# A change to a kernel

A Trainium2 kernel in Tile. Each change is traced through the code before it is run; then its result is given, and at the end why.

## The inputs

From the reference program:

~~~python
D_MODEL = 1024
BATCH = 1
SEQ = 256
DEPTH = 1
D_MIX = D_MODEL
D_CONV = D_MIX // 2
CONV_GROUPS = 8
D_GLA = D_MIX - D_CONV
GLA_HEADS = 4
HEAD_V = D_GLA // GLA_HEADS
HEAD_K = HEAD_V // 2
D_GLA_K = GLA_HEADS * HEAD_K
GATE_RANK = 16
GATE_NORMALIZER = 16.0
CHUNK = 64
D_FF = 2816
CONV_WIDTH = 3
EPS = 1e-6
SPLIT_SIZES = (D_CONV, D_CONV, D_CONV,
               D_GLA_K, D_GLA_K, D_GLA, D_GLA,
               GATE_RANK, GATE_RANK)
D_IN = sum(SPLIT_SIZES)
QBLK = 128
P_DIM = 256
MLA_HEADS = 8
Q_LORA = 256
KV_LORA = 128
NOPE_D = 64
ROPE_D = 32
V_D = 64
ROPE_THETA = 10000.0
ML_HEADS = 4
ML_HD = 128
ML_W = ML_HEADS * ML_HD
CONV_K = 4
MIX_W = MLA_HEADS * V_D + ML_W
IN_W = Q_LORA + KV_LORA + ROPE_D + ML_W + ML_W + ML_HEADS + ML_HEADS
N_GROUPS = 4
EXPERTS_PER_GROUP = 8
N_EXPERTS = N_GROUPS * EXPERTS_PER_GROUP
TOP_K = 2
D_EXPERT = 256
MOE_BLK = 128
_drawn_inputs = setup_inputs
def setup_inputs(seed=0):
    out = dict(first_inputs(seed))
    for name, value in second_inputs(seed + 1).items():
        if name != "x":
            out[name + "_2"] = value
    return out
def setup_inputs(seed=0):
    import zlib
    import numpy as np
    out = dict(_drawn_inputs(seed))
    spreads = {}
    factors = {'gate_bias_fwd': 2.871,
     'gate_bias_bwd': 2.804,
     'q_norm_g_2': 8.0,
     'kv_norm_g_2': 7.984,
     'conv_b_2': 3.882,
     'b_igate_2': 64.0,
     'mh_norm_g_2': 13.791,
     'ml_skip_2': 24.863,
     'b_router_group_2': 64.0,
     'b_router_expert_2': 42.057,
     'norm_ple_g_2': 64.0,
     'norm_ffn_g_2': 6.189}
    for name, (base, spread) in spreads.items():
        noise = np.random.default_rng([zlib.crc32(name.encode()), seed]).standard_normal(out[name].shape)
        drawn = base * np.exp(spread * noise) if base else spread * noise
        out[name] = jnp.asarray(drawn.astype(out[name].dtype))
    for name, factor in factors.items():
        out[name] = (out[name] * factor).astype(out[name].dtype)
    return out
~~~

## The kernel

This version passes the check below. Parts that the changes do not touch are left out, as marked.

~~~python
import math
from contextlib import ExitStack
import numpy as np
import concourse.bass as bass
import concourse.tile as tile
from concourse import mybir
FT = mybir.dt.float32
FR = mybir.dt.float32r
BF = mybir.dt.bfloat16
I32 = mybir.dt.int32
U32 = mybir.dt.uint32
AF = mybir.ActivationFunctionType
OP = mybir.AluOpType
AX = mybir.AxisListType
PSUM = bass.MemoryType.PSUM
T = 256
D = 1024
KT = 8
FF = 22
EPS = 1e-6
LAG = 2
COLS = {}
def _col_layout():
    at = 0
    for name, n in (("g_mix", 8), ("g_mix_post", 8), ("g_ffn", 8), ("g_ffn_post", 8), ("conv_a", 12),
                    ("gate_bias", 4), ("head_norm", 1), ("conv_ffn", 132), ("g_mix2", 8), ("g_q", 2),
                    ("g_kv", 1), ("conv_w", 16), ("conv_b", 4), ("mh_norm", 4), ("ml_skip", 4),
                    ("g_moe", 8), ("g_ple", 8), ("gate_if", 2), ("rope", 4), ("slot", 16)):
        COLS[name] = (at, n)
        at += n
    return at
NCOL = _col_layout()
class Act:
    SETS = {AF.Exp: "natural_log_exp_and_others", AF.Ln: "natural_log_exp_and_others", AF.Silu: "silu_and_others",
            AF.Tanh: "silu_and_others", AF.Sin: "silu_and_others"}
    def __init__(self, tc):
        self.tc, self.eng = tc, tc.nc.scalar
        self.dma_start = self.eng.dma_start
        self.now, self.users, self.load, self.block = None, [], None, None
    def order(self, later, earlier):
        self.tc.add_manual_dep(later, earlier.name, mybir.DependencyInfo(mybir.DependencyClass.NoSync,
                                                                         mybir.DependencyReason.DATA), reason="table set")
    def table(self, name):
        b = self.tc.nc.cur_bb
        if b is not self.block:
            self.block, self.users, self.load = b, [], None
        if name != self.now:
            ld = self.eng.preload_act_table_set(name).ins
            for u in self.users:
                self.order(ld, u)
            self.now, self.users, self.load = name, [], ld
    def activation(self, out, in_, func, **kw):
        name = self.SETS.get(func)
        if name:
            self.table(name)
        i = self.eng.activation(out, in_, func, **kw)
        if name:
            if self.load is not None:
                self.order(i.ins, self.load)
            self.users.append(i.ins)
        return i
class Kern:
    def __init__(self, ctx, tc, I, out, dump=None):
        self.ctx, self.tc, self.I, self.out, self.dump = ctx, tc, I, out, dump
        self.nc = tc.nc
        self.V, self.A, self.PE, self.SP, self.G = self.nc.vector, Act(tc), self.nc.tensor, self.nc.sync, self.nc.gpsimd
    def col(self, name, i=0, rows=slice(None)):
        at, n = COLS[name]
        return self.cols[rows, at + i:at + i + 1]
    def copy_r(self, out, in_, scale=1.0):
        self.A.activation(out, in_, AF.Copy, scale=scale)
    def split(self, hl, src, scale=None):
        if scale is None:
            self.A.activation(hl[:, 0], src, AF.Copy)
            self.V.tensor_tensor(hl[:, 1], src, hl[:, 0].bitcast(FT), op=OP.subtract)
        else:
            self.A.activation(hl[:, 0], src, AF.Copy, scale=scale)
            self.V.scalar_tensor_tensor(hl[:, 1], src, scale, hl[:, 0].bitcast(FT), op0=OP.mult, op1=OP.subtract)
    def mm3(self, ps, wH, wL, xH, xL, first, last):
        mm = self.PE.matmul
        mm(ps, wH, xH, start=first, stop=False, skip_group_check=True)
        mm(ps, wH, xL, start=False, stop=False, skip_group_check=True)
        mm(ps, wL, xH, start=False, stop=last, skip_group_check=True)
    def mm(self, ps, lhsT, rhs, first=True, last=True):
        self.PE.matmul(ps, lhsT, rhs, start=first, stop=last, skip_group_check=True)
    def rsqrt(self, out, src):
        self.A.activation(out, src, AF.Ln, bias=self.epsc[:, 0:1])
        self.A.activation(out, out, AF.Exp, scale=-0.5)
    def acc(self, name="acc"):
        return self.pp.tile([128, 512], FT, name=name, tag="acc", bufs=4)
    def bank(self, name="mm"):
        return self.pp.tile([128, 512], FT, name=name, tag="mm", bufs=4)
    def stream_init(self, raw, hl):
        self.raw_bufs, self.hl_bufs = raw, hl
        self.pages, self.where = [], []
        self.n_load = self.n_prep = self.n_take = 0
        self.raw_t, self.hl_t = {}, {}
    def stream_add(self, dram, n_units):
        for u in range(n_units):
            if u % 2 == 0:
                self.pages.append((dram[u // 2], min(2, n_units - u)))
            self.where.append((len(self.pages) - 1, u % 2))
    def _load(self):
        j = self.n_load
        if j < len(self.pages):
            src, n = self.pages[j]
            t = self.wring.tile([128, 2048], FT, name="raw", tag="raw", bufs=self.raw_bufs)
            self.SP.dma_start(t[:, 0:n * 1024], src[:, 0:n * 1024])
            self.raw_t[j] = t
            self.n_load += 1
    def _prep(self):
# ... lines 112 to 115 left out
        hl = self.wring.tile([128, 2, 1024], FR, name="hl", tag="hl", bufs=self.hl_bufs)
# ... lines 117 to 119 left out
        if i == self.pages[pg][1] - 1:
            del self.raw_t[pg]
            while self.n_load < min(len(self.pages), pg + 1 + self.raw_bufs):
                self._load()
    def take(self):
        u = self.n_take
        while self.n_prep <= u:
            self._prep()
        self.n_take += 1
        return self.hl_t.pop(u)
    def pump(self):
        while self.n_prep < min(self.n_take + self.hl_bufs - 1, len(self.where)):
            self._prep()
    def strips(self, extra=None, bank=None):
        bank = bank or self.bank
        ps = [bank(), bank()]
        for j in range(4):
            w = self.take().rearrange("p a (k n) -> p a k n", k=2)
            for k in range(2):
# ... lines 139 to 141 left out
                for s in range(4):
                    ms = slice(s * 128, (s + 1) * 128)
                    self.mm3(ps[s // 2][:, (s % 2) * T:(s % 2 + 1) * T], w[:, 0, k, ms], w[:, 1, k, ms],
                             self.xH[:, kt], self.xL[:, kt], kt == 0 and s % 2 == 0, kt == KT - 1)
            self.pump()
        return [p.rearrange("p (a t) -> p a t", a=2) for p in ps]
    def rows_product(self, acc, hls, acts, first, last):
        for b in range(4):
            for i, (hl, a) in enumerate(zip(hls, acts)):
                for s in range(2):
                    ms = slice((2 * b + s) * 128, (2 * b + s + 1) * 128)
                    self.mm3(acc[b][:, s * T:(s + 1) * T], hl[:, 0, ms], hl[:, 1, ms], a[:, 0], a[:, 1],
                             first and i == 0 and s == 0, last and i == len(hls) - 1)
    def run(self):
        tc, nc, ctx = self.tc, self.nc, self.ctx
        self.const = ctx.enter_context(tc.tile_pool(name="const", bufs=1))
        self.pp = ctx.enter_context(tc.tile_pool(name="psum", bufs=1, space=PSUM))
        self.wring_cm = tc.tile_pool(name="wring", bufs=1, side="right")
# ... lines 160 to 165 left out
        self.lp = ctx.enter_context(tc.tile_pool(name="long", bufs=1, reuse_waits="tile"))
        with tc.tile_pool(name="b1", bufs=1) as self.b1:
            bm_cm = tc.tile_pool(name="bm", bufs=1)
# ... lines 169 to 178 left out
    def consts(self):
        nc, V, A, G = self.nc, self.V, self.A, self.G
        c = self.const
        jp = self.bm.tile([128, 128], I32, name="jp")
        G.iota(jp, pattern=[[1, 128]], base=0, channel_multiplier=-1)
        self.ident = c.tile([128, 128], FT, name="ident")
        V.tensor_scalar(self.ident, jp, 0, None, op0=OP.is_equal)
        self.ident1 = self.bm.tile([128, 128], FT, name="ident1")
        V.tensor_scalar(self.ident1, self.ident, 1.0, None, op0=OP.add)
        self.upper = c.tile([128, 128], I32, name="upper")
        V.tensor_scalar(self.upper, jp, 0, None, op0=OP.is_gt)
        self.ones = c.tile([128, 128], FT, name="ones")
        G.memset(self.ones, 1.0)
        self.onesh = c.tile([128, 128], FT, name="onesh")
        G.memset(self.onesh, 1.0 / 128)
    def mixer(self, bm_cm):
        nc, V, A, G, PE, SP = self.nc, self.V, self.A, self.G, self.PE, self.SP
        I, b1, c, bm = self.I, self.b1, self.const, self.bm
        mm, mm3, col = self.mm, self.mm3, self.col
        self.cols = c.tile([128, NCOL], FT, name="cols")
        xT = self.xT = c.tile([128, KT, T], FT, name="xT", tag="c8")
        lr_raw = bm.tile([128, KT, 32], FT, name="lr_raw")
        gup = bm.tile([128, 512], FT, name="gup")
# ... lines 202 to 210 left out
        self.onesD = c.tile([128, 128], FT, name="onesD")
        G.memset(self.onesD, 1.0 / D)
        self.epsc = c.tile([128, 2], FT, name="epsc")
        G.memset(self.epsc[:, 0:1], EPS)
        G.memset(self.epsc[:, 1:2], 1.0)
        xHL = self.lp.tile([128, 2, KT, T], FR, name="xHL", tag="hlA")
        sq = b1.tile([128, KT, T], FT, name="sq", tag="w8", bufs=3)
        lrw = bm.tile([128, 2, KT, 32], FR, name="lrw")
# ... lines 219 to 231 left out
        rb = bm.tile([128, T], FT, name="rb")
        rb2 = bm.tile([128, T], FT, name="rb2")
        rb_b2 = rb[:, None, :].to_broadcast([128, 2, T])
        rb2_b2 = rb2[:, None, :].to_broadcast([128, 2, T])
        lrT = bm.tile([128, T], FT, name="lrT")
        V.memset(lrT, 0.0)
        p_lr = self.acc()
        def lr(kt):
            mm3(p_lr[0:32, 0:T], lrw[:, 0, kt], lrw[:, 1, kt], xH[:, kt], xL[:, kt], kt == 0, kt == KT - 1)
# ... lines 241 to 249 left out
        q = bm.tile([128, 2, T], FT, name="q")
        k = bm.tile([128, 2, T], FT, name="k")
# ... lines 252 to 254 left out
        mn = bm.tile([128, 4, T], FT, name="mn", tag="g4", bufs=6)
        e = bm.tile([128, 4, T], FT, name="e", tag="g4", bufs=6)
        cum = bm.tile([128, 4, 2, 128], FT, name="cum", tag="g4", bufs=6)
        cm = bm.tile([128, 4, 2, 128], FT, name="cm", tag="g4", bufs=6)
        ep = bm.tile([128, 4, T], FT, name="ep", tag="g4", bufs=6)
        en = bm.tile([128, 4, T], FT, name="en", tag="g4", bufs=6)
        fac = bm.tile([128, 4], FT, name="fac")
        qd = bm.tile([128, 2, 2, T], FT, name="qd", tag="m4", bufs=5)
        kd = bm.tile([128, 2, 2, T], FT, name="kd", tag="m4", bufs=5)
        for s in range(4):
            src = ppre[s // 2][:, (s % 2) * T:(s % 2 + 1) * T]
            A.activation(e[:, s], src, AF.Abs, bias=col("gate_bias", s))
            V.tensor_scalar(mn[:, s], src, col("gate_bias", s), 0.0, op0=OP.add, op1=OP.min)
        A.activation(e, e, AF.Exp, scale=-1.0)
        A.activation(e, e, AF.Ln, bias=self.epsc[:, 1:2])
# ... lines 270 to 301 left out
        rcol = bm.tile([128, 2], FT, name="rcol")
        v = bm.tile([128, 2, 512], FT, name="v", tag="m4", bufs=5)
# ... lines 304 to 307 left out
        at = bm.tile([128, 2, 2, 2, 128], FT, name="at")
# ... lines 309 to 320 left out
        ktok = bm.tile([128, 4, 128], FT, name="ktok")
# ... lines 322 to 328 left out
        sgo = bm.tile([128, 4, T], FT, name="sgo", tag="m4", bufs=5)
        for g, pg in enumerate(self.strips()):
            V.tensor_tensor(sgo[:, 2 * g:2 * g + 2], pg, rb_b2, op=OP.mult)
        st = bm.tile([128, 4, T], FT, name="st", tag="m4", bufs=5)
# ... lines 333 to 345 left out
        yHL = self.lp.tile([128, 2, KT, T], FR, name="yHL", tag="hlB")
        cvt = lambda n: bm.tile([128, 2, T], FT, name=n, tag="cv", bufs=5)
        def conv_out(i0, u, pb):
            a = cvt("ca")
            for i in range(2):
                A.activation(a[:, i], u[:, i], AF.Copy, scale=col("conv_a", 4 + i0 + i))
                V.scalar_tensor_tensor(a[:, i, 1:], u[:, i, :-1], col("conv_a", i0 + i), a[:, i, 1:], op0=OP.mult,
                                       op1=OP.add)
                V.scalar_tensor_tensor(a[:, i, :-1], u[:, i, 1:], col("conv_a", 8 + i0 + i), a[:, i, :-1], op0=OP.mult,
                                       op1=OP.add)
            V.tensor_tensor(a, a, rb_b2, op=OP.mult)
            V.tensor_tensor(a, pb, a, op=OP.mult)
            self.split(yHL[:, :, i0:i0 + 2], a)
# ... lines 359 to 364 left out
        osq = bm.tile([128, 4, T], FT, name="osq", tag="g4", bufs=6)
        ro = bm.tile([128, 4, T], FT, name="ro", tag="g4", bufs=6)
        ob = bm.tile([128, 4, T], FT, name="ob", tag="g4", bufs=6)
# ... lines 368 to 398 left out
        xHL = self.lp.tile([128, 2, KT, T], FR, name="xHL2", tag="hlA")
# ... lines 400 to 403 left out
    def boundary(self, acc, xT, g_post, g_next, xHL):
        V, A, b1, mm, col = self.V, self.A, self.b1, self.mm, self.col
        sq = b1.tile([128, KT, T], FT, name="sqy", tag="w8", bufs=3)
        y = b1.tile([128, KT, T], FT, name="yg", tag="w8", bufs=3)
# ... lines 408 to 415 left out
        r = b1.tile([128, T], FT, name="rp", tag="rp", bufs=2)
        self.rsqrt(r, ps[:, 0:T])
        rb = r[:, None].to_broadcast([128, 2, T])
        self.sq = b1.tile([128, KT, T], FT, name="sqx", tag="w8", bufs=3)
# ... lines 420 to 427 left out
    def norm_factor(self, out):
        ps = self.bank()
        for kt in range(KT):
            self.mm(ps[:, 0:T], self.onesD, self.sq[:, kt], kt == 0, kt == KT - 1)
        self.rsqrt(out, ps[:, 0:T])
    def feed_forward(self):
        V, A, b1, mm, col, tc = self.V, self.A, self.b1, self.mm, self.col, self.tc
        ff_cm = tc.tile_pool(name="ff", bufs=1, reuse_waits="tile")
        ff = ff_cm.__enter__()
        self.b2c_cm = tc.tile_pool(name="b2c", bufs=1, side="right", reuse_waits="tile")
        self.b2c = self.b2c_cm.__enter__()
        r2 = b1.tile([128, T], FT, name="rn", tag="rp", bufs=2)
        acc = [self.acc() for _ in range(4)]
        NG = FF // 2
        aHL = {}
        for n in range(NG + 1):
            if n < NG:
# ... lines 445 to 448 left out
                u = ff.tile([128, 4, T], FT, name="fu", tag="fu", bufs=2)
                w = ff.tile([128, 4, T], FT, name="fw", tag="fw", bufs=2)
# ... lines 451 to 463 left out
                aHL[n] = ff.tile([128, 2, 2, T], FR, name="aHL", tag="aHL", bufs=3)
                self.split(aHL[n], u[:, 2:4])
            if n:
                a = aHL.pop(n - 1)
                if n == NG:
                    self.rows_product(acc, [self.take(), self.take()], [a[:, :, 0], a[:, :, 1]], False, True)
                    self.pump()
                else:
                    for j in range(2):
                        self.rows_product(acc, [self.take()], [a[:, :, j]], n == 1 and j == 0, False)
                        self.pump()
            if n == 2:
# ... lines 476 to 478 left out
        self.r3 = self.b2c.tile([128, T], FT, name="r3")
        self.x2T = self.xT
        xHL = self.lp.tile([128, 2, KT, T], FR, name="x2HL", tag="hlA")
# ... lines 482 to 485 left out
    def bcast_rows(self, ap, n, rows=128):
        return bass.AP(tensor=ap.tensor, offset=ap.offset, ap=[[0, rows], [1, n]])
    def consts2(self, ff):
        V, A, G, SP, c, b2c, I, col = self.V, self.A, self.G, self.SP, self.const, self.b2c, self.I, self.col
        self.w_m = b2c.tile([128, 3, 4, 128], FT, name="w_m")
        SP.dma_start(self.w_m, I["w_m"])
        self.wr = c.tile([128, KT, 36], FT, name="wr")
        SP.dma_start(self.wr, I["w_r"])
        self.br = c.tile([128, 36], FT, name="br")
        SP.dma_start(self.br, self.bcast_rows(I["b_r"], 36))
        at = COLS["g_moe"][0]
        V.tensor_tensor(self.wr, self.wr, self.cols[:, at:at + KT, None].to_broadcast([128, KT, 36]), op=OP.mult)
        r = slice(64, 128)
        pi_ = ff.tile([128, T], I32, name="pos_i", tag="cv", bufs=3)
        G.dma_start(pi_[r], self.bcast_rows(I["pos"], T, 64))
        cs = self.cs = b2c.tile([128, T], FT, name="cs")
        G.memset(cs[0:64], 1.0)
        ang = ff.tile([128, T], FT, name="ang", tag="cv", bufs=3)
        kk = ff.tile([128, T], FT, name="kk", tag="cv", bufs=3)
# ... lines 505 to 509 left out
        for cc in (6.28125, 0.0019350051879882812, 3.0199159795074593e-07):
            V.scalar_tensor_tensor(ang[r], kk[r], -cc, ang[r], op0=OP.mult, op1=OP.add)
        V.tensor_scalar(ang[r], ang[r], col("rope", 2, r), 3.1415925, op0=OP.add, op1=OP.min)
        V.tensor_scalar(ang[r], ang[r], -3.1415925, None, op0=OP.max)
        A.activation(cs[r], ang[r], AF.Sin)
        V.tensor_scalar(cs[r], cs[r], col("rope", 3, r), None, op0=OP.mult)
        tri = self.tri = b2c.tile([128, 384], FT, name="tri")
# ... lines 517 to 520 left out
        sel = self.sel = b2c.tile([128, 4, 128], FT, name="sel")
# ... lines 522 to 524 left out
        rep = self.rep = b2c.tile([128, 64], FT, name="rep")
# ... lines 526 to 528 left out
        mrow = self.mrow = b2c.tile([128, 128], BF, name="mrow")
        mcol = self.mcol = b2c.tile([128, 2, 512], BF, name="mcol")
# ... lines 531 to 535 left out
        self.rows = b2c.tile([128, 3, T], FT, name="rows")
        G.memset(self.rows, 0.0)
    def block2(self):
        tc, nc, c = self.tc, self.nc, self.const
        V, A, G, PE, SP, I = self.V, self.A, self.G, self.PE, self.SP, self.I
        mm, mm3, col = self.mm, self.mm3, self.col
        lp = self.lp
        b2_cm = tc.tile_pool(name="b2", bufs=1, reuse_waits="tile")
# ... lines 544 to 547 left out
        rr = b2.tile([128, 2, T], FT, name="rr")
        cHL = b2.tile([128, 2, 3, T], FR, name="cHL")
        fz, iz, fe, bb, ur = [b2.tile([128, T], FT, name=n, tag="k1", bufs=5) for n in ("fz", "iz", "fe", "bb", "ur")]
        pHL = b2.tile([128, 2, 2, T], FR, name="pHL")
        xm = b2.tile([128, 4, T + 3], FT, name="xm")
        qT = b2.tile([128, 8, T], FT, name="qT")
        kT = b2.tile([128, 8, T], FT, name="kT")
        first_p = [b2.tile([128, 512], FT, name="p", tag="p", bufs=5)]
        first_pt = [b2.tile([128, 384], FT, name="pt", tag="pt", bufs=3)]
        va = b2.tile([128, 2, 512], FT, name="va")
        first_mx = [b2.tile([128, 2, 4], FT, name="mx", tag="mx", bufs=6)]
        pmi, pcq = self.strips()
        self.norm_factor(r3)
        cc = b2.tile([128, 3, T], FT, name="cc", tag="a4", bufs=2)
        csq = b2.tile([128, 3, T], FT, name="csq", tag="a4", bufs=2)
# ... lines 563 to 584 left out
        V.tensor_tensor(ur[64:128], ur[64:128], cs[64:128], op=OP.mult)
        V.tensor_scalar(fz[g], fz[g], col("gate_if", 1, g), 0.0, op0=OP.add, op1=OP.min)
        V.tensor_tensor_scan(out=bb[g], data0=fz[g], data1=fe[g], initial=0.0, op0=OP.add, op1=OP.subtract)
        V.scalar_tensor_tensor(rows[g, 0], iz[g], col("gate_if", 0, g), bb[g], op0=OP.add, op1=OP.subtract)
# ... lines 589 to 595 left out
        xc = b2.tile([128, 4, T], FT, name="xc")
        sz = b2.tile([128, 4, T], FT, name="sz")
# ... lines 598 to 635 left out
        yHL = lp.tile([128, 2, KT, T], FR, name="yHL2", tag="hlA")
        SC = 1.0 / math.sqrt(96)
        def soft(t, h0):
            n = 4 if t == 0 else 2
            ks = 128 * (t + 1)
            ps = self.bank()
# ... lines 642 to 645 left out
            mx = first_mx.pop() if first_mx else b2.tile([128, 2, 4], FT, name="mx", tag="mx", bufs=6)
            V.tensor_reduce(mx[:, 0, 0:n], pv, axis=AX.X, op=OP.max)
            V.tensor_scalar(mx[:, 0, 0:n], mx[:, 0, 0:n], -SC, None, op0=OP.mult)
            p = first_p.pop() if first_p else b2.tile([128, 512], FT, name="p", tag="p", bufs=5)
# ... lines 650 to 655 left out
        def attend(hp, p0, p1):
            po = self.acc()
            for s in range(2):
# ... lines 659 to 663 left out
                pt = first_pt.pop() if first_pt else b2.tile([128, 384], FT, name="pt", tag="pt", bufs=3)
                if s:
                    A.activation(pt, ps[:, 0:384], AF.Copy)
                else:
                    V.tensor_copy(pt, ps[:, 0:384])
                r = slice(64 * s, 64 * s + 64)
# ... lines 670 to 673 left out
        mq = b2.tile([128, 4, T], FT, name="mq", tag="a4", bufs=2)
        mk = b2.tile([128, 4, T], FT, name="mk", tag="a4", bufs=2)
        mv = b2.tile([128, 2, 4, 129], FT, name="mv")
        G.memset(mv[:, :, :, 128:129], 1.0)
        def ml_qk():
            for n, dst in ((0, mq), (1, mk)):
                for h in range(4):
                    if h % 2 == 0:
                        ps = self.bank()
                    mm(ps[:, (h % 2) * T:(h % 2 + 1) * T], w_m[:, n, h], xc[:, h])
                    if h % 2:
                        A.activation(dst[:, h - 1:h + 1], ps.rearrange("p (a t) -> p a t", a=2), AF.Copy)
            for h in range(4):
                V.tensor_scalar(xc[:, h], xc[:, h], col("ml_skip", h), None, op0=OP.mult)
        gc = b2.tile([128, 2, 2, 4], FT, name="gc")
        def ml_v():
            for t in range(2):
                ps = self.bank()
                for h in range(4):
                    mm(ps[:, h * 128:(h + 1) * 128], xm[:, h, 3 + t * 128:3 + (t + 1) * 128], w_m[:, 2, h])
                A.activation(mv[:, t, :, 0:128], ps.rearrange("p (h e) -> p h e", h=4), AF.Copy)
            pco = self.bank()
            for n, r in ((0, 0), (1, 2)):
                for t in range(2):
                    PE.transpose(pco[:, (2 * n + t) * 128:(2 * n + t + 1) * 128], rows[:, r, t * 128:(t + 1) * 128],
                                 self.ident)
            V.tensor_copy(gc.rearrange("p n t h -> p (n t) h"), pco.rearrange("p (a k) -> p a k", a=4)[:, :, 32:36])
        ams = {}
        def ml_scores(h):
# ... lines 703 to 707 left out
            w = b2.tile([128, 384], FT, name="mw", tag="mw", bufs=2)
# ... lines 709 to 712 left out
            am = ams[h] = b2.tile([128, 384], FT, name="am", tag="am", bufs=3)
            V.scalar_tensor_tensor(am, ps[:, 0:384], 128.0 ** -0.5, w, op0=OP.mult, op1=OP.mult)
        def ml_out(hp):
            pn = [self.bank(), self.bank()]
            dn = b2.tile([128, 4], FT, name="dn", tag="dn", bufs=2)
            st = b2.tile([128, 4, 6], FT, name="bst", tag="bst", bufs=2)
            mv_ = b2.tile([128, 4, 2], FT, name="bmv", tag="bmv", bufs=2)
            vr = b2.tile([128, 4], FT, name="vr", tag="vr", bufs=2)
            hn = b2.tile([128, 2, 2, 128], FT, name="hn", tag="hn", bufs=2)
            for t in range(2):
                for i in range(2):
                    h = 2 * hp + i
                    am = ams[h]
                    parts = [(am[:, 0:128], 0)] if t == 0 else [(am[:, 128:T], 0), (am[:, T:384], 1)]
                    for j, (a, s) in enumerate(parts):
                        mm(pn[t][:, i * 129:(i + 1) * 129], a, mv[:, s, h], j == 0, j == len(parts) - 1)
# ... lines 729 to 752 left out
            o = b2.tile([128, 2, T], FT, name="mo", tag="mo")
# ... lines 754 to 776 left out
        p3 = soft(0, 4)
        attend(1, p0, p2)
        p4, p5 = soft(1, 4), soft(1, 6)
        ml_v()
        ml_scores(0)
        attend(2, p3, p4)
        ml_scores(1)
        attend(3, p3, p5)
        ml_out(0)
        ml_scores(2)
        ml_scores(3)
        ml_out(1)
        b2_cm.__exit__(None, None, None)
        self.ring = self.ctx.enter_context(tc.tile_pool(name="ring", bufs=1, reuse_waits="tile"))
        self.load_pages(1 + self.NR)
        acc = [[self.acc() for n in range(2)] for t in range(2)]
        for t in range(2):
            for kt in range(KT):
                mm(acc[t][kt // 4][:, (kt % 4) * 128:(kt % 4 + 1) * 128], x2T[:, kt, t * 128:(t + 1) * 128], self.ident,
                   kt % 4 == 0, False)
        for kts in [(kt,) for kt in range(5)] + [(5, 6, 7)]:
            hls = [self.take() for _ in kts]
            for t in range(2):
                ts = slice(t * 128, (t + 1) * 128)
                for n in range(2):
                    ns = slice(n * 512, (n + 1) * 512)
                    for hl, kt in zip(hls, kts):
                        mm3(acc[t][n], yHL[:, 0, kt, ts], yHL[:, 1, kt, ts], hl[:, 0, ns], hl[:, 1, ns], False,
                            kt == KT - 1)
            self.pump()
        self.x3_ps = acc
        self.b2c_cm.__exit__(None, None, None)
        self.wring_cm.__exit__(None, None, None)
        if self.dump == "x3":
            x3 = c.tile([128, 2, D], FT, name="x3", tag="c8")
            for t in range(2):
                for n in range(2):
                    V.tensor_copy(x3[:, t, n * 512:(n + 1) * 512], acc[t][n])
            SP.dma_start(self.out, x3)
            return
        self.moe()
    NR, NX = 11, 4
    def page_init(self):
        self.n_page = 0
        self.page2 = self.lp.tile([128, 2, 2048], FT, name="pg2", tag="hlB")
        self.pl = self.page2[:, 0].rearrange("p (t n) -> p t n", t=2)
        self.pT = self.page2[:, 0, 1536:].rearrange("p (k t) -> p k t", k=2)
        self.SP.dma_start(self.pT, self.I["pT"])
        self.todo = [(2 * g + e, j) for g in range(16) for j in range(3) for e in range(2)]
        self.epages = {}
    def page(self, src, dt=FT):
        j = self.n_page % (2 + self.NR + self.NX)
        self.n_page += 1
        if j == 0:
            if dt != FT:
                return self.page(src, dt)
            t = self.page2[:, 1]
        elif j < 1 + self.NR:
            t = self.ring.tile([128, 2048], dt, name="pg", tag=f"pg{j}")
        elif j < 1 + self.NR + self.NX:
            t = self.mp.tile([128, 2048], dt, name="px", tag=f"px{j}")
        else:
            t = self.const.tile([128, 2048], dt, name="pc", tag="c8")
        if src is not None:
            self.SP.dma_start(t, src)
        return t
    def load_pages(self, n):
        while self.todo and self.n_page < n:
            e, j = self.todo.pop(0)
            self.epages[e, j] = self.page(self.I["we"][3 * e + j])
    def rsqrt_col(self, pool, out, x, n):
        V = self.V
        yi = pool.tile([128, n], I32, name="rs_i", tag="rs_i", bufs=2)
        t = pool.tile([128, n], FT, name="rs_t", tag="rs_t", bufs=2)
        V.tensor_scalar(yi, x.bitcast(I32), 1, None, op0=OP.logical_shift_right)
        V.tensor_scalar(yi, yi, -1, 0x5f3759df, op0=OP.mult, op1=OP.add)
        y = yi.bitcast(FT)
        for i in range(3):
            V.tensor_tensor(t, y, y, op=OP.mult)
            V.scalar_tensor_tensor(t, t, -0.5, x, op0=OP.mult, op1=OP.mult)
            V.scalar_tensor_tensor(out, t, 1.5, y, op0=OP.add, op1=OP.mult)
            y = out
    def moe(self):
        tc, nc, c, lp = self.tc, self.nc, self.const, self.lp
        V, A, G, PE, SP, I = self.V, self.A, self.G, self.PE, self.SP, self.I
        mm, mm3, col = self.mm, self.mm3, self.col
        ctx = self.ctx
        mp = self.mp = ctx.enter_context(tc.tile_pool(name="moe", bufs=1, side="right", reuse_waits="tile"))
        pages, load_pages = self.epages, self.load_pages
        load_pages(1 + self.NR + self.NX)
        ic = mp.tile([128, T], FT, name="ic")
        G.iota(ic.rearrange("p (e r) -> p e r", e=4), pattern=[[256, 4], [1, 64]], base=0, channel_multiplier=0,
               allow_small_or_imprecise_dtypes=True)
        ie = mp.tile([128, 32], FT, name="ie")
        G.iota(ie, pattern=[[256, 32]], base=0, channel_multiplier=0, allow_small_or_imprecise_dtypes=True)
        ig = mp.tile([128, 8], FT, name="ig")
        G.iota(ig, pattern=[[1024, 8]], base=0, channel_multiplier=0, allow_small_or_imprecise_dtypes=True)
        rev = mp.tile([128, 32], FT, name="rev")
        G.iota(rev, pattern=[[-1, 32]], base=32, channel_multiplier=0, allow_small_or_imprecise_dtypes=True)
        upb = mp.tile([128, 128], BF, name="upb")
        V.tensor_copy(upb, self.upper)
        onb = mp.tile([128, 128], BF, name="onb")
        V.memset(onb, 1.0)
        x3 = c.tile([128, 2, D], FT, name="x3", tag="c8")
        hr = lp.tile([128, 2, 2, D], FR, name="hr", tag="hlA")
        ss = mp.tile([128, 4], FT, name="ss")
        xt = mp.tile([128, 2, KT, 128], FT, name="x3T", tag="xg", bufs=2)
        lg = mp.tile([128, 2, 36], FT, name="lg")
        rt = [mp.tile([128, 10], FT, name="rt", tag=f"rt{t}") for t in range(2)]
        oh = mp.tile([128, 2, 2, 32], FT, name="oh")
        pk = mp.tile([128, 2, 32], BF, name="pk")
        r4 = mp.tile([128, 2], FT, name="r4")
        for t in range(2):
            for n in range(2):
# ... lines 891 to 893 left out
                sqj = mp.tile([128, 512], FT, name="sqj", tag="gh", bufs=2)
# ... lines 895 to 916 left out
        cw = mp.tile([128, 5, 2], FT, name="cw")
        rk = mp.tile([128, 2, 32], FT, name="rk")
        V.tensor_tensor(rk, prk[:, 0:64].rearrange("p (t e) -> p t e", t=2), ie[:, None].to_broadcast([128, 2, 32]),
                        op=OP.add)
        jo = mp.tile([128, 2, 2, 32], FT, name="jo")
# ... lines 922 to 935 left out
        mxi = mp.tile([128, 1], I32, name="mxi")
        V.tensor_reduce(rt[0][:, 0:1], pmx[:, 0:32], axis=AX.X, op=OP.max)
        V.tensor_copy(mxi, rt[0][:, 0:1])
        cg = mp.tile([128, 2, 2, 8], FT, name="cg")
        load_pages(2 + self.NR + self.NX)
        identR = c.tile([128, 128], FR, name="identR", tag="upper")
        V.tensor_copy(identR, self.ident)
# ... lines 943 to 945 left out
        def gather_prep(b):
            gh = mp.tile([128, 2, T], FR, name="gh", tag="gh", bufs=2)
            for t in range(2):
                c0, c1 = (cg[:, n, t, b:b + 1] if b else cw[:, n, t:t + 1] for n in range(2))
                V.tensor_scalar(gh[:, t], ic, c0, None, op0=OP.is_equal)
                V.scalar_tensor_tensor(gh[:, t], ic, c1, gh[:, t].bitcast(FT), op0=OP.is_equal, op1=OP.add)
            xgs[b] = (gh, mp.tile([128, KT, T], FT, name="xg", tag="xg", bufs=2))
        def gather(b, k2):
            gh, xg = xgs[b]
            ps = self.bank()
            for k in range(2):
                kt = 2 * k2 + k
                ks = slice(kt * 128, (kt + 1) * 128)
                for t in range(2):
                    for s in range(2):
                        mm(ps[:, k * T:(k + 1) * T], hr[:, s, t, ks], gh[:, t], t + s == 0, t + s == 2)
                if k:
                    A.activation(xg[:, kt], ps[:, k * T:(k + 1) * T], AF.Copy, scale=col("g_moe", kt))
                else:
                    V.tensor_scalar(xg[:, kt], ps[:, k * T:(k + 1) * T], col("g_moe", kt), None, op0=OP.mult)
        def scatter_prep(g):
            gt = mp.tile([128, T], FR, name="gt", tag="gt", bufs=2)
            ws = mp.tile([128, 4], FT, name="wsl", tag="wsl", bufs=3)
            pid = col("slot", g)
            V.tensor_scalar(gt, rowb[:, 0], pid, None, op0=OP.is_equal)
            V.scalar_tensor_tensor(gt, rowb[:, 1], pid, gt.bitcast(FT), op0=OP.is_equal, op1=OP.add)
            jk = mp.tile([128, T], FT, name="jk", tag="jkk")
            for n in range(2):
                V.scalar_tensor_tensor(jk, rowb[:, n], pid, rowb[:, 2 + n], op0=OP.is_equal, op1=OP.mult,
                                       accum_out=ws[:, n:n + 1])
            V.tensor_tensor(ws[:, 2:3], ws[:, 0:1], ws[:, 1:2], op=OP.add)
            V.scalar_tensor_tensor(jk, gt.bitcast(FT), 1.0, rowb[:, 4], op0=OP.mult, op1=OP.mult, accum_out=ws[:, 3:4])
            gts[g] = (gt, ws[:, 2:3], ws[:, 3:4])
        ys = {}
        def up(g):
            xg = xgs[g // 2][1]
            ps = self.bank()
            for kt in range(KT):
                for e in range(2):
                    w = pages[2 * g + e, kt // 4].rearrange("p (k n) -> p k n", k=4)
                    s0 = (g % 2) * 128 + 64 * e
                    mm(ps[64 * e:64 * e + 64], xg[:, kt, s0:s0 + 64], w[:, kt % 4], kt == 0, kt == KT - 1)
            return ps
        def glu(g, ps):
            a = mp.tile([128, T], FT, name="ea", tag="ea")
            A.activation(a, ps[:, 0:T], AF.Silu, scale=gts[g][2])
            V.scalar_tensor_tensor(a, ps[:, T:2 * T], gts[g][2], a, op0=OP.mult, op1=OP.mult)
            return a
        def act_t(a):
            ps = self.bank()
            for f in range(2):
                PE.transpose(ps[:, f * 128:(f + 1) * 128], a[:, f * 128:(f + 1) * 128], self.ident)
            at = mp.tile([128, 2, 128], FT, name="eat", tag="eat")
            V.tensor_copy(at, ps[:, 0:T].rearrange("p (f s) -> p f s", f=2))
            return at
        def down(g, at):
            gt, ws = gts[g][:2]
            yh = mp.tile([128, 2, D], FR, name="yh", tag="yh", bufs=1)
            for n in range(2):
                ps = self.bank()
                ns = slice(n * 512, (n + 1) * 512)
                for f in range(2):
                    for e in range(2):
                        w = pages[2 * g + e, 2].rearrange("p (f n) -> p f n", f=2)
                        mm(ps[64 * e:64 * e + 64], at[:, f, 64 * e:64 * e + 64], w[:, f, ns], f == 0, f == 1)
                A.activation(yh[:, 0, ns], ps, AF.Copy, scale=ws)
                V.scalar_tensor_tensor(yh[:, 1, ns], ps, ws, yh[:, 0, ns].bitcast(FT), op0=OP.mult, op1=OP.subtract)
            ys[g] = yh
        def scatter(g):
            gt, yh = gts.pop(g)[0], ys.pop(g)
            for t in range(2):
                for n in range(2):
                    for s in range(2):
                        mm(acc[t][n], gt[:, t * 128:(t + 1) * 128], yh[:, s, n * 512:(n + 1) * 512], False,
                           g == 15 and s == 1)
        gather_prep(0)
        for k2 in range(4):
            gather(0, k2)
        V.tensor_tensor(cg, cw[:, 0:2, :, None].to_broadcast([128, 2, 2, 8]),
                        ig[:, None, None].to_broadcast([128, 2, 2, 8]), op=OP.subtract)
        pu = up(0)
        rowb = mp.tile([128, 5, T], FT, name="rowb", tag="rowb")
        dg = mp.tile([128, 2, 5, 128], FT, name="dg", tag="yh")
        pr = [self.bank(), self.bank()]
        for t in range(2):
            V.tensor_tensor(dg[:, t], self.ident[:, None].to_broadcast([128, 5, 128]),
                            cw[:, :, t, None].to_broadcast([128, 5, 128]), op=OP.mult)
            mm(pr[0], self.ones, dg[:, t, 0:4].rearrange("p n k -> p (n k)"))
            A.activation(rowb[:, 0:4, t * 128:(t + 1) * 128], pr[0].rearrange("p (n k) -> p n k", n=4), AF.Copy)
            if t == 0:
                pr[0] = self.bank()
            mm(pr[1][:, t * 128:(t + 1) * 128], self.ones, dg[:, t, 4])
        A.activation(rowb[:, 4], pr[1][:, 0:T], AF.Copy)
        for t in range(2):
            for n in range(2):
                for s in range(2):
                    mm(acc[t][n], identR, hr[:, s, t, n * 512:(n + 1) * 512], s == 0, False)
        scatter_prep(0)
        for g in range(16):
            b = g // 2 + 1
            if g % 2 == 0 and b < 8:
                gather_prep(b)
            a = glu(g, up(g) if g else pu)
            if g and g != 12:
                scatter(g - 1)
            if b < 8:
                gather(b, 2 * (g % 2))
            at = act_t(a)
            if b < 8:
                gather(b, 2 * (g % 2) + 1)
            down(g, at)
            if g == 11:
                scatter(11)
                self.overflow(acc, hr, cw, rowb, mxi)
            if g < 15:
                scatter_prep(g + 1)
            load_pages(6 * g + 6 + 2 + self.NR + self.NX + (3 if g >= 11 else 0))
        wpg = [self.page(I["wpg"][j]) for j in range(4)]
        scatter(15)
        self.tail(acc, wpg)
    def route(self, t, lg, rt, oh, pk, rev):
        V, mp = self.V, self.mp
        gl = lg[:, 32:36]
        eq = mp.tile([128, 36], FT, name="eq", tag="eq", bufs=2)
        lm = mp.tile([128, 32], FT, name="lm", tag="lm", bufs=2)
        V.tensor_reduce(rt[:, 0:1], gl, axis=AX.X, op=OP.max)
        V.scalar_tensor_tensor(eq[:, 32:36], gl, rt[:, 0:1], rev[:, 0:4], op0=OP.is_equal, op1=OP.mult)
        V.tensor_reduce(rt[:, 9:10], eq[:, 32:36], axis=AX.X, op=OP.max)
        V.tensor_scalar(eq[:, 32:36], eq[:, 32:36], rt[:, 9:10], 1.0, op0=OP.is_equal, op1=OP.subtract)
        V.scalar_tensor_tensor(lm.rearrange("p (g e) -> p g e", g=4), eq[:, 32:36, None].to_broadcast([128, 4, 8]), 1e30,
                               lg[:, 0:32].rearrange("p (g e) -> p g e", g=4), op0=OP.mult, op1=OP.add)
        for n in range(2):
            m = rt[:, 1 + n:2 + n]
            V.tensor_reduce(m, lm, axis=AX.X, op=OP.max)
            V.scalar_tensor_tensor(eq[:, 0:32], lm, m, rev, op0=OP.is_equal, op1=OP.mult)
            V.tensor_reduce(rt[:, 9:10], eq[:, 0:32], axis=AX.X, op=OP.max)
            V.tensor_scalar(oh[:, n], eq[:, 0:32], rt[:, 9:10], None, op0=OP.is_equal)
            if n == 0:
                V.scalar_tensor_tensor(lm, oh[:, 0], -3e30, lm, op0=OP.mult, op1=OP.add)
        V.tensor_tensor(pk, oh[:, 0], oh[:, 1], op=OP.add)
        V.tensor_tensor(rt[:, 3:4], rt[:, 2:3], rt[:, 1:2], op=OP.subtract)
        V.tensor_scalar(rt[:, 4:8], gl, rt[:, 0:1], None, op0=OP.subtract)
    def overflow(self, acc, hr, cw, rowb, mxi):
        tc, nc, mp = self.tc, self.nc, self.mp
        V, A, G, PE, SP, I = self.V, self.A, self.G, self.PE, self.SP, self.I
        mm, col = self.mm, self.col
        NS = 96
        most = nc.values_load(mxi[0:1, 0:1], min_val=0, max_val=T)
        pg = [self.page(None) for _ in range(3)]
        with tc.If(most > 64):
            ids = self.const.tile([128, 2 * NS + 2], FT, name="ids", tag="wr")
            G.iota(ids[:, 0:2 * NS], pattern=[[1, 2 * NS]], base=64, channel_multiplier=0,
                   allow_small_or_imprecise_dtypes=True)
            G.iota(ids[:, 2 * NS:], pattern=[[NS, 2]], base=64, channel_multiplier=1, allow_small_or_imprecise_dtypes=True)
            with tc.For_i(0, 32, 1) as e:
                for j in range(3):
                    SP.dma_start(pg[j], I["we"][bass.ds(e * 3 + j, 1)].rearrange("o p n -> p (o n)"))
                gh = mp.tile([128, 2, 2 * NS], FR, name="gho", tag="gh", bufs=2)
                for t in range(2):
                    V.tensor_scalar(gh[:, t], ids[:, 0:2 * NS], cw[:, 0, t:t + 1], None, op0=OP.is_equal)
                    V.scalar_tensor_tensor(gh[:, t], ids[:, 0:2 * NS], cw[:, 1, t:t + 1], gh[:, t].bitcast(FT),
                                           op0=OP.is_equal, op1=OP.add)
                xg = mp.tile([128, KT, 2 * NS], FT, name="xgo", tag="xg", bufs=2)
                for kt in range(KT):
                    ps = self.bank()
# ... lines 1111 to 1115 left out
                for q in range(2):
# ... lines 1117 to 1120 left out
                    gt = mp.tile([128, T], FR, name="gto", tag="gt", bufs=2)
                    jk = mp.tile([128, T], FT, name="jko", tag="jkk")
                    ws = mp.tile([128, 4], FT, name="wso", tag="wsl", bufs=3)
# ... lines 1124 to 1132 left out
                    a = mp.tile([128, T], FT, name="eao", tag="ea")
# ... lines 1134 to 1138 left out
                    at = mp.tile([128, 2, NS], FT, name="eato", tag="eat")
                    V.tensor_copy(at, pt[:, 0:2 * NS].rearrange("p (f s) -> p f s", f=2))
                    yh = mp.tile([128, 2, D], FR, name="yho", tag="yh", bufs=1)
# ... lines 1142 to 1156 left out
    def tail(self, acc, wpg):
        lp, mp = self.lp, self.mp
        V, A, PE, SP, I = self.V, self.A, self.PE, self.SP, self.I
        gf = mp.tile([128, D], FT, name="gf", tag="xg", bufs=2)
        SP.dma_start(gf, self.bcast_rows(I["g_final"], D))
        hls = []
        for kt in range(KT):
            hl = self.page(None, FR).rearrange("p (a n) -> p a n", a=2)
            self.split(hl, wpg[kt // 2][:, (kt % 2) * 1024:(kt % 2 + 1) * 1024], self.col("g_ple", kt))
            hls.append(hl)
        x4 = self.page(None).rearrange("p (t n) -> p t n", t=2)
        if self.dump == "x4":
            for t in range(2):
                for n in range(2):
                    V.tensor_copy(x4[:, t, n * 512:(n + 1) * 512], acc[t][n])
            SP.dma_start(self.out, x4)
            return
        xHL = lp.tile([128, 2, 2, KT * 128], FR, name="x4HL", tag="hlA")
        sqj = mp.tile([128, 512], FT, name="sqk", tag="gh", bufs=2)
        ss = mp.tile([128, 4], FT, name="ss5")
        r5 = mp.tile([128, 2], FT, name="r5")
        for t in range(2):
            for n in range(2):
                ns = slice(n * 512, (n + 1) * 512)
                V.tensor_copy(x4[:, t, ns], acc[t][n])
                A.activation(sqj, acc[t][n], AF.Square, accum_out=ss[:, 2 * t + n:2 * t + n + 1])
                ps = self.bank()
                for k in range(4):
                    kt = 4 * n + k
                    PE.transpose(ps[:, k * 128:(k + 1) * 128], x4[:, t, kt * 128:(kt + 1) * 128], self.ident)
                self.split(xHL[:, :, t, ns], ps)
            s1 = ss[:, 2 * t:2 * t + 1]
            V.tensor_tensor(s1, s1, ss[:, 2 * t + 1:2 * t + 2], op=OP.add)
            V.tensor_scalar(s1, s1, 4.0 / D, 4 * EPS, op0=OP.mult, op1=OP.add)
            self.rsqrt_col(mp, r5[:, t:t + 1], s1, 1)
        out = mp.tile([128, 2, D], FT, name="fo", tag="yh")
        s6 = mp.tile([128, 4], FT, name="s6")
        r6 = mp.tile([128, 2], FT, name="r6")
        for t in range(2):
            for n in range(2):
                ns = slice(n * 512, (n + 1) * 512)
                ps = self.bank()
                for kt in range(KT):
                    ks = slice(kt * 128, (kt + 1) * 128)
                    self.mm3(ps, xHL[:, 0, t, ks], xHL[:, 1, t, ks], hls[kt][:, 0, ns], hls[kt][:, 1, ns], kt == 0,
                             kt == KT - 1)
                th = mp.tile([128, 512], FT, name="th", tag="gh", bufs=2)
                A.activation(th, ps, AF.Tanh, scale=r5[:, t:t + 1])
                V.scalar_tensor_tensor(th, th, 1.0, self.pl[:, t, ns], op0=OP.add, op1=OP.mult)
                V.tensor_tensor(x4[:, t, ns], x4[:, t, ns], th, op=OP.add)
                A.activation(th, x4[:, t, ns], AF.Square, accum_out=s6[:, 2 * t + n:2 * t + n + 1])
            s1 = s6[:, 2 * t:2 * t + 1]
            V.tensor_tensor(s1, s1, s6[:, 2 * t + 1:2 * t + 2], op=OP.add)
            V.tensor_scalar(s1, s1, 1.0 / D, EPS, op0=OP.mult, op1=OP.add)
            self.rsqrt_col(mp, r6[:, t:t + 1], s1, 1)
            for n in range(2):
                ns = slice(n * 512, (n + 1) * 512)
                V.scalar_tensor_tensor(out[:, t, ns], x4[:, t, ns], r6[:, t:t + 1], gf[:, ns], op0=OP.mult, op1=OP.mult)
                SP.dma_start(self.out[:, t, ns], out[:, t, ns])
def _strip(w, cols):
    k = w.shape[0] // 128
    return w[:, cols].reshape(k, 128, -1).transpose(1, 0, 2)
def _unit(a):
    return np.ascontiguousarray(a).reshape(128, 1024)
def _pages(units):
    assert len(units) % 2 == 0
    u = np.stack(units).reshape(len(units) // 2, 2, 128, 1024).transpose(0, 2, 1, 3)
    return np.ascontiguousarray(u).reshape(len(units) // 2, 128, 2048)
def layout(x):
    f = np.float32
    g = {k: np.asarray(v) for k, v in x.items()}
    A = {}
    A["xT"] = np.ascontiguousarray(g["x"][0].T.reshape(8, 128, T).transpose(1, 0, 2))
    cols = np.zeros((128, NCOL), f)
    def put(name, a):
        at, n = COLS[name]
        a = np.asarray(a, f)
        cols[:a.shape[1], at:at + n] = a.reshape(n, -1).T
# ... lines 1235 to 1251 left out
    at = COLS["gate_if"][0]
    cols[32:36, at] = g["b_igate_2"][0]
    cols[32:36, at + 1] = g["b_fgate_2"][0]
    at = COLS["rope"][0]
    inv = (f(1) / np.power(f(10000.0), np.arange(0, 32, 2, dtype=f) / f(32))).astype(f)
    cols[64:128, at] = np.tile(inv, 4)
# ... lines 1258 to 1262 left out
    at = COLS["slot"][0]
# ... lines 1264 to 1269 left out
    A["w_lr"] = np.ascontiguousarray(_strip(w_in, ar(3072, 3104)))
    up = np.zeros((32, 512), f)
    up[0:16, 0:256] = g["gate_up_fwd"][0]
    up[16:32, 256:512] = g["gate_up_bwd"][0]
    A["gate_up"] = up
    units = []
    def four(w, starts):
        c4 = _strip(w, np.concatenate([ar(at, at + 128) for at in starts]))
        units.extend(_unit(c4[:, 2 * j:2 * j + 2]) for j in range(4))
# ... lines 1279 to 1332 left out
def kernel(**inputs):
# ... lines 1334 to 1337 left out
    aps = {k: nc.dram_tensor("in_" + k, a.shape, mybir.dt.from_np(a.dtype), kind="ExternalInput").ap()
           for k, a in arrays.items()}
    out = nc.dram_tensor("out", (128, 2, D), FT, kind="ExternalOutput").ap()
# ... lines 1341 to 1347 left out
~~~

## The check

Each version is built for the chip and then run in the instruction-level simulator with its race detector on. The run must end, and the outputs must be finite and agree with the reference within bounds. A version can fail by a data race, a semaphore race, a deadlock, NaN or inf, wrong values, a read of memory that it has not written, or a refusal by the build. The simulator fills memory that was never written with NaN and refuses most reads of bytes that still belong to an earlier tile. Tile gives a tile its slot at its first write; tiles of one tag take their slots in the order in which the code first writes them, while other ready work may be reordered; a deadlock over slots is found when the kernel is built.

## Change 1, to the kernel above

~~~diff
--- before.py
+++ after.py
@@ -822,7 +822,11 @@
         self.pl = self.page2[:, 0].rearrange("p (t n) -> p t n", t=2)
         self.pT = self.page2[:, 0, 1536:].rearrange("p (k t) -> p k t", k=2)
         self.SP.dma_start(self.pT, self.I["pT"])
-        self.todo = [(2 * g + e, j) for g in range(16) for j in range(3) for e in range(2)]
+        self.todo = []
+        for g in range(17):
+            a = [(2 * g + e, j) for j in range(2) for e in range(2) if g < 16]
+            b = [(2 * g - 2 + e, 2) for e in range(2) if g]
+            self.todo += b + a if g == 12 else a + b
         self.epages = {}
     def page(self, src, dt=FT):
         j = self.n_page % (2 + self.NR + self.NX)
@@ -1045,21 +1049,26 @@
             b = g // 2 + 1
             if g % 2 == 0 and b < 8:
                 gather_prep(b)
-            a = glu(g, up(g) if g else pu)
+            a = glu(g, pu)
             if g and g != 12:
                 scatter(g - 1)
             if b < 8:
                 gather(b, 2 * (g % 2))
-            at = act_t(a)
-            if b < 8:
                 gather(b, 2 * (g % 2) + 1)
+            if g:
+                at = act_t(a)
+            if g < 15 and g != 11:
+                pu = up(g + 1)
+            if g == 0:
+                at = act_t(a)
             down(g, at)
             if g == 11:
                 scatter(11)
                 self.overflow(acc, hr, cw, rowb, mxi)
+                pu = up(12)
             if g < 15:
                 scatter_prep(g + 1)
-            load_pages(6 * g + 6 + 2 + self.NR + self.NX + (3 if g >= 11 else 0))
+            load_pages(min(96, 6 * g + 10 - (g == 10)) + 2 + self.NR + self.NX + (3 if g >= 11 else 0))
         wpg = [self.page(I["wpg"][j]) for j in range(4)]
         scatter(15)
         self.tail(acc, wpg)
~~~

### Trace

1. The hunks.
 - `page_init`: `self.todo` is rebuilt over `range(17)`. This changes the order of expert pages through `page2[:,1]`, tags `pg1..pg11`, `px12..px15` and `c8`.
 - Loop head: `glu(g, pu)` replaces `up(g) if g else pu`. A `mm` bank is now carried between iterations.
 - Loop middle: both gathers come before `act_t`, and `up(g + 1)` is issued early, before `act_t` only at g = 0.
 - g = 11: `pu = up(12)` comes after `self.overflow(...)`.
 - The `load_pages` bound changes, with one page less at g = 10.

2. The list. `b + a if g == 12 else a + b` parses as a choice between two sums. Let a_g be the four up pages of g, and b_g its two down pages. Trip 0 gives a0 (items 0..3). Trip 1 gives a1 (4..7), b0 (8, 9). Trip 11 gives a11 (64..67), b10 (68, 69). Trip 12 gives b11 (70, 71), then a12 (72..75). Trip 13 gives a13 (76..79), b12 (80, 81). Trip 16 gives b15 (94, 95). All 32 × 3 keys occur once, 96 in total, so no key is lost.

3. Is every page loaded before it is looked up? The period is 2 + 11 + 4 = 17, and 17 pages are loaded before the loop.
 - g = 0: `up(1)` needs items to 7 and `down(0)` needs 8, 9; 17 are present.
 - Middle g: `up(g+1)` reaches 6g+7 and `down(g)` reaches 6g+9, against 6(g-1)+27 = 6g+21 loaded.
 - g = 11: `down(11)` needs 70, 71 and `up(12)` needs 72..75; 86 pages are loaded.
 - g = 14: `up(15)` needs 88..91, all loaded by the end of g = 12 (step 5).
 No dictionary miss and no read of an unloaded page results.

4. Does a load overwrite a page not yet read? Page p takes the slot of p-17. After g ≤ 9, n = 6g+27, so pages to 6g+9 are replaced. By then `up` has run through a_{g+1} and `down` through b_g, which is 4 + 6(g+1) = 6g+10 items. The counts agree exactly. Slot 0 matters most, because `t = self.page2[:, 1]` is one lasting tile and follows code order only. Page 17 replaces 0 at g = 0 (a0, read). Page 68 replaces 51 (b7) at the end of g = 7, after `down(7)`. Page 85 replaces 68 (b10) at the end of g = 10, after `down(10)`. Each is read earlier in the code.

5. Overflow and the +3.
 - At g = 10, n = 69 + 17 = 86. The three `self.page(None)` calls take 86, 87, 88, slots 1, 2, 3. They replace 69 (b10), 70 and 71 (b11). `down(11)` stands before `self.overflow`, so these are read. Page a12 sits in slots 4..7, untouched by the DMAs inside the If. Without the minus one, page 89 would replace 72, still unread; the subtraction and the swapped order at 12 account for each other.
 - At g = 11, n = 76 + 17 + 3 = 96, so pages 89..95 replace 72..78. Items 76..78 belong to a13, read only by `up(13)` at g = 12. Is that a fault?
 - Slots 8, 9, 10 are pooled tags `pg8..pg10`, not slot 0. A new tile waits for the release of the old one, which depends on all its accessors. `up(13)` needs pages 76..79, loaded long before, and `xgs[6]`; neither needs those three DMAs. The wait has no cycle. The earlier code ran ahead in the same manner: its bound 92 put pages 89..91 over 72..74 before `up(12)`. The cost is a delayed DMA on the SP queue.
 - At g = 12 the remaining pages 96..98 replace 79..81, consumed by `up(13)` and `down(12)`. `wpg` takes 99..102, replacing 82..85, all read by then. Slot 0 at 102 replaces page 85, a14's last page, read by `up(14)` at g = 13. The tail starts at 103, as before the change.

6. Is `xg` complete before the early `up`? At odd g, `up(g + 1)` uses `xgs[(g+1)//2]`, which is b = g//2 + 1. `gather(b, 2)` and `gather(b, 3)` now both precede it, after 0 and 1 at g-1. At even g it uses `xgs[g//2]`, finished earlier. At g = 14, b = 8 gathers nothing and `up(15)` uses `xgs[7]`, finished at g = 13. Tag `xg` has two buffers: at even g, tile b replaces b-2, whose last reader `up(2b-3)` came earlier. `xgo` in overflow takes the place of b = 5, last read by `up(11)` at g = 10, while b = 6 stays live for `up(12)`. Two slots suffice.

7. PSUM. Tag `mm` has four banks. From `up(g+1)` to `glu(g+1)` one bank is held. Between them in code come one `act_t` bank at g = 0 and the two banks of `down`. `down`'s banks are freed by `A.activation(yh...)` and the vector subtraction, which need only `ws` and `yh`. `glu(g+1)` needs `gts[g+1]`, written by `scatter_prep(g+1)` at the end of the trip, and `ea`, freed by `act_t(g)`, already issued. No wait leads back to the held bank. At g = 11 `pu` of 11 is read at the head and `up(12)` is after the If, so no bank is carried across the conditional block, whose body is partly left out.

8. The remaining single buffers. `ea`: `glu(g+1)` writes after `act_t(g)` in code. `eat`: `act_t(g)` follows `down(g-1)`. `yh`: `down(g)` follows `scatter(g-1)`, or `scatter(11)` at 12. These orders are unchanged. The operands of `up` are the same as before, with M = 64 outputs in different quadrants and `kt == 0` starting each, so the Trainium skill's rule on clearing per bank × quadrant leaves the two experts apart.

9. `pu` values. Before the loop it is `up(0)`. The guard `g < 15 and g != 11` plus the line after overflow gives `up(1)..up(15)` once each, each used by the next `glu`. Nothing is stale at g = 12.

10. Weighing. The riskiest access is the g = 11 prefetch over a13's slots; `tag=f"pg{j}"` with tile release closes it, and the slot-0 loads all follow their readers in code. No certain fault was found; the residue is a scheduler surprise over slots. The forecast is a pass.

Verdict before the run: it passes the check (chance of passing: 87 in 100).

### Result

The version passed the check.

## Why change 1 passed

A near version deadlocked:

~~~text
DeadlockException: Deadlock detected!
Tile pg_6016 (needed by I-6017, BassTileConditionalBlock from kernel.py::1104) is waiting for a slot of tag 'pg4' of pool 'ring' (bufs=1); all of that tag's slots are held by pg_5746.
Tile pg_6207 (needed by I-6208, InstDMACopy from kernel.py::845) is waiting for a slot of tag 'pg5' of pool 'ring' (bufs=1); all of that tag's slots are held by pg_5748.
Tile pg_6209 (needed by I-6210, InstDMACopy from kernel.py::845) is waiting for a slot of tag 'pg6' of pool 'ring' (bufs=1); all of that tag's slots are held by pg_5750.
[cut]
~~~

From that version to this one:

~~~diff
--- before.py
+++ after.py
@@ -1069,5 +1069,5 @@
             if g < 15:
                 scatter_prep(g + 1)
-            load_pages(min(96, 6 * g + 10) + 2 + self.NR + self.NX + (3 if g >= 11 else 0))
+            load_pages(min(96, 6 * g + 10 - (g == 10)) + 2 + self.NR + self.NX + (3 if g >= 11 else 0))
         wpg = [self.page(I["wpg"][j]) for j in range(4)]
         scatter(15)
~~~

The tightest place is the load at the end of g = 10, the last one before `self.overflow(acc, hr, cw, rowb, mxi)` at g = 11. Its `self.page(None)` calls claim three slots for the conditional block, and `pu = up(12)` comes after that block. Here n = 69 + 17 = 86, so the three pages are 86, 87 and 88, in slots 1, 2 and 3. They replace page 69 (read by `down(10)`) and pages 70 and 71 (read by `down(11)`), all read before the If. Pages 72..75, for `up(12)`, keep slots 4..7.

Without `- (g == 10)`, n is 87 and the three pages are 87, 88 and 89. Page 89 falls in slot 4, held by page 72. That page is released only by `up(12)`, traced after the block. The block waits for the slot, and the slot waits for an instruction behind the block.

The message names this: `pg_6016`, needed by `BassTileConditionalBlock`, waits for tag 'pg4'. The lines for 'pg5' and 'pg6' fit the g = 11 loads of pages 90 and 91, likely stuck behind the same block.

The deciding rule is in the code and message, with the check's order within a tag: a `bufs=1` slot is freed only after its tile's last accessor, an If is one scheduling unit, and tiles of one tag take their slots in the order in which the code first writes them, so the `mm` bank of `up(12)` comes after those of the If. Swapping to `b + a` at g = 12 puts `down(11)`'s pages ahead of `up(12)`'s.

On a chip. No chip run of this version is shown, and a pass in the simulator leaves that open.

The trace in hindsight. The forecast was right. Step 5 decided it: it counted 86 pages at g = 10, placed the overflow pages in slots 1, 2 and 3, and said that without the subtraction page 89 would meet the unread page 72. The near version's message bears this out, as a deadlock over 'pg4'. Step 10 ranked the g = 11 prefetch as riskiest; that access reaches pages 76..78 after the block, and the pass settles it for the checker. Step 7's word on banks inside the If rests on a body partly left out; the pass settles it.

To carry over. When loads are moved around a conditional block that claims rotating single-buffer slots, compute which page each claim replaces and check that its last reader is traced before the block.
